# A change to a kernel

A Trainium2 kernel in raw Bass. Each change is traced through the code before it is run; then its result is given, and at the end why.

## The inputs

From the reference program:

~~~python
D_MODEL = 1024
BATCH = 1
SEQ = 1024
DEPTH = 2
DEC_BATCH = 1
DEC_SEQ = 32
PAST_LEN = 256
CHUNK = 64
N_AB_LAYERS = (DEPTH + 1) // 2
N_C_LAYERS = DEPTH // 2
A_WIDTH = D_MODEL // 2
B_WIDTH = D_MODEL // 2
B_GROUPS = 8
B_HEAD_DIM = B_WIDTH // B_GROUPS
GMLP_CHUNK = 128
CONV_A_WIDTH = 31
C_WIDTH = D_MODEL
CONV_C_WIDTH = 3
D_FF = 2816
CONV_F_WIDTH = 3
EPS = 1e-6
kernel_name = "hybrid_streaming_conv_gmlp_encoder_step"
_drawn_inputs = setup_inputs
def setup_inputs(seed: int = 0) -> dict:
    key = jax.random.key(seed)
    ks = jax.random.split(key, 24)
    nrm = jax.random.normal
    f32 = jnp.float32
    d = D_MODEL
    return {
        "x_prompt": nrm(ks[0], (BATCH, SEQ, d), f32),
        "x_sample": nrm(ks[1], (DEC_BATCH, DEC_SEQ, d), f32),
        "state_conv_a": 0.5 * nrm(ks[2], (N_AB_LAYERS, DEC_BATCH, CONV_A_WIDTH - 1, A_WIDTH), f32),
        "state_conv_c": nrm(ks[3], (N_C_LAYERS, DEC_BATCH, CONV_C_WIDTH - 1, C_WIDTH), f32),
        "state_ffn": nrm(ks[4], (DEPTH, DEC_BATCH, CONV_F_WIDTH - 1, D_FF), f32),
        "norm_mix": 1.0 + 0.05 * nrm(ks[5], (DEPTH, d), f32),
        "norm_ffn": 1.0 + 0.05 * nrm(ks[6], (DEPTH, d), f32),
        "norm_final": 1.0 + 0.05 * nrm(ks[7], (d,), f32),
        "w_in_ab": nrm(ks[8], (N_AB_LAYERS, d, 2 * A_WIDTH + 2 * B_WIDTH), f32) * d ** -0.5,
        "conv_a_w": nrm(ks[9], (N_AB_LAYERS, CONV_A_WIDTH, A_WIDTH), f32) * CONV_A_WIDTH ** -0.5,
        "conv_a_b": 0.02 * nrm(ks[10], (N_AB_LAYERS, A_WIDTH), f32),
        "ln_a_g": 1.0 + 0.05 * nrm(ks[11], (N_AB_LAYERS, A_WIDTH), f32),
        "ln_a_b": 0.02 * nrm(ks[12], (N_AB_LAYERS, A_WIDTH), f32),
        "ln_v_g": 1.0 + 0.05 * nrm(ks[13], (N_AB_LAYERS, B_WIDTH), f32),
        "ln_v_b": 0.02 * nrm(ks[14], (N_AB_LAYERS, B_WIDTH), f32),
        "ws_b": nrm(ks[15], (N_AB_LAYERS, B_GROUPS, GMLP_CHUNK, GMLP_CHUNK), f32) * GMLP_CHUNK ** -0.5,
        "bs_b": 1.0 + 0.05 * nrm(ks[16], (N_AB_LAYERS, B_GROUPS, GMLP_CHUNK), f32),
        "w_out_ab": nrm(ks[17], (N_AB_LAYERS, A_WIDTH + B_WIDTH, d), f32) * (A_WIDTH + B_WIDTH) ** -0.5,
        "w_in_c": nrm(ks[18], (N_C_LAYERS, d, 3 * C_WIDTH), f32) * d ** -0.5,
        "conv_c_w": nrm(ks[19], (N_C_LAYERS, CONV_C_WIDTH, C_WIDTH), f32) * CONV_C_WIDTH ** -0.5,
        "w_out_c": nrm(ks[20], (N_C_LAYERS, C_WIDTH, d), f32) * C_WIDTH ** -0.5,
        "w_up": nrm(ks[21], (DEPTH, d, 2 * D_FF), f32) * d ** -0.5,
        "conv_f_w": nrm(ks[22], (DEPTH, CONV_F_WIDTH, D_FF), f32) * CONV_F_WIDTH ** -0.5,
        "w_down": nrm(ks[23], (DEPTH, D_FF, d), f32) * D_FF ** -0.5,
    }
def setup_inputs(seed=0):
    import zlib
    import numpy as np
    out = dict(_drawn_inputs(seed))
    spreads = {}
    factors = {'conv_a_b': 2.819, 'ln_a_b': 5.895, 'ln_v_b': 3.01}
    for name, (base, spread) in spreads.items():
        noise = np.random.default_rng([zlib.crc32(name.encode()), seed]).standard_normal(out[name].shape)
        drawn = base * np.exp(spread * noise) if base else spread * noise
        out[name] = __import__('jax').numpy.asarray(drawn.astype(out[name].dtype))
    for name, factor in factors.items():
        out[name] = (out[name] * factor).astype(out[name].dtype)
    return out
~~~

## The kernel

This version passes the check below. Parts that the changes do not touch are left out, as marked.

~~~python
import numpy as np
import concourse.bass as bass
from concourse import mybir
from contextlib import ExitStack
F32 = mybir.dt.float32
F32R = mybir.dt.float32r
ALU = mybir.AluOpType
ACT = mybir.ActivationFunctionType
P = 128
D = 1024
SEQ = 1024
DEC = 32
DFF = 2816
AW = 512
TAPS_A = 31
EPS = 1e-6
KD = D // P
SAMPLE = SEQ + 2
COLS = 1062
CH = COLS // 3
ROW_TILES = 9
# ... lines 22 to 24 left out
HA = TAPS_A - 1
A_COLS = HA + SEQ + HA + DEC
AO_COLS = A_COLS - HA
AO_SAMPLE = SEQ + HA
POOL_TAPS = 10
DVE_TAPS = TAPS_A - POOL_TAPS
_SIZES = [("gain", 5 * KD), ("conv_a_w", 4 * TAPS_A), ("conv_a_b", 4), ("ln_a_g", 4), ("ln_a_b", 4),
# ... lines 32 to 39 left out
AB_SLABS = 24
JOB_A = [0, 2, 4, 14]
JOB_V = [6, 7, 9, 11]
JOB_VT = [8, 10, 12, 13]
JOB_S = [16, 18, 20, 22]
# ... lines 45 to 51 stand in the diff
C_JOBS = 56
JOB0 = [0, AB_JOBS, AB_JOBS + FF_JOBS, AB_JOBS + FF_JOBS + C_JOBS]
SLAB0 = [0, AB_SLABS, AB_SLABS + FF_SLABS, AB_SLABS + FF_SLABS + C_SLABS]
N_SLABS = AB_SLABS + 2 * FF_SLABS + C_SLABS
N_JOBS = JOB0[3] + FF_JOBS
def _jobs_after_slab():
    after = []
# ... lines 59 to 63 left out
    after += [JOB_DOWN_B + 2 * (s + 1) for s in range(4)]
    after += [JOB_DOWN_A + 2 * (s + 1) for s in range(4)]
# ... lines 66 to 76 left out
def evacuated(job):
    return job + 1 if isinstance(job, int) and job < JOB_V[0] else job - 7
# ... lines 79 to 82 left out
def build(nc, x_in, slabs, consts_in, mix_in, bs_in, lnv_in, y_out, a_state, c_state, f_state, v_out):
    with ExitStack() as ctx:
        def sb(name, cols, dt=F32):
            return ctx.enter_context(nc.sbuf_tensor(name, [P, cols], dt))
        def sem(name):
            return ctx.enter_context(nc.semaphore(name))
# ... lines 89 to 100 left out
        ident = sb("ident", P)
# ... lines 102 to 109 left out
        rstd = sb("rstd", ROW_TILES)
        neg_mean = sb("neg_mean", ROW_TILES)
# ... lines 112 to 116 left out
        psum = ctx.enter_context(nc.psum_tensor("psum", [P, 8, 512], F32))
        def cst(name, at, n=1):
            return const[:, bass.ds(OFF[name] + at, n)]
        x_t = x[:].rearrange("p (m n) -> p m n", m=KD)
        hi_t = xg_hi[:].rearrange("p (m n) -> p m n", m=KD)
# ... lines 122 to 133 left out
        tmp = [work[:, 4 * A_COLS + i * COLS:4 * A_COLS + (i + 1) * COLS] for i in range(2)]
        at = 4 * A_COLS + 2 * COLS
        tap_prod = [sumsq[:, 0:AO_COLS], work[:, at:at + AO_COLS]]
        conv_acc = psum[:, 6:8, :].rearrange("p a b -> p (a b)")
        first_square = [work[:, m * COLS:(m + 1) * COLS] for m in range(KD)]
# ... lines 139 to 150 left out
        x_loaded = [sem(f"x_loaded{m}") for m in range(KD)]
# ... lines 152 to 157 left out
        tile_done = sem("tile_done")
        tile_evacuated = sem("tile_evacuated")
        xg_hi_ready = sem("xg_hi_ready")
        xg_ready = sem("xg_ready")
        square_ready = sem("square_ready")
# ... lines 163 to 176 left out
        glu_written = sem("glu_written")
        a_tap = sem("a_tap")
        a_tap_product = sem("a_tap_product")
        a_pool_sum = sem("a_pool_sum")
        a_conv_done = sem("a_conv_done")
        a_acc_s = sem("a_acc_s")
# ... lines 183 to 185 left out
        ln_spread = sem("ln_spread")
        ln_copied = sem("ln_copied")
# ... lines 188 to 190 left out
        row_stats = sem("row_stats")
# ... lines 192 to 194 left out
        neg_mean_ready = sem("neg_mean_ready")
# ... lines 196 to 206 left out
        def _(sp):
            def load_slab(n, slot):
                sp.dma_start(raw[:, slot * SLAB:(slot + 1) * SLAB],
                             slabs[bass.ds(n, 1), :, :].rearrange("s p n -> p (s n)")).then_inc(raw_loaded[slot], 16)
            def load_slabs(first, end):
                for n in range(first, end):
                    sp.wait_ge(weights_ready, n - 1)
                    load_slab(n, n % 2)
# ... lines 215 to 223 stand in the diff
            load_slabs(2, 4)
            sp.wait_ge(xg_ready, KD)
            sp.wait_ge(squares_summed, sums_before(1))
            sp.dma_start(mix_w, mix_in.rearrange("p (g i) -> p g i", g=8)).then_inc(mix_loaded, 16)
# ... lines 228 to 233 left out
            sp.wait_ge(tile_evacuated, evacuated(JOB_S[3]))
            sp.wait_ge(v_stored, 16)
            sp.wait_ge(a_conv_done, 6)
            load_x(0)
            load_x(1)
# ... lines 239 to 248 left out
            sp.wait_ge(glu_written, 20)
# ... lines 250 to 258 left out
            for m in range(KD):
# ... lines 260 to 263 left out
                sp.dma_start(y_out[m * P:(m + 1) * P, :], x_t[:, m, :]).then_inc(stored, 16)
            sp.wait_ge(stored, 16 * (3 + KD))
        @block.tensor
        def _(pe):
            def split_product(out, w_at, slot, hi, lo, start, stop):
                s = slice(slot * SLAB + w_at * P, slot * SLAB + (w_at + 1) * P)
                nc.tensor.matmul(out, w_hi[:, s], hi, start=start, stop=False)
                nc.tensor.matmul(out, w_hi[:, s], lo, start=False, stop=False)
                return nc.tensor.matmul(out, w_lo[:, s], hi, start=False, stop=stop)
# ... lines 273 to 278 stand in the diff
                        last = split_product(bank(pset, c), k, slot, hi_t[:, k, cols], lo_t[:, k, cols],
                                             k == 0, k == KD - 1)
                return last
            def banks_free(job):
                if isinstance(job, int) and JOB_V[0] <= job - 2 <= JOB_VT[3]:
                    pe.wait_ge(v_evacuated, job - 2 - JOB_V[0] + 1)
                elif not isinstance(job, int) or job >= 2:
                    pe.wait_ge(tile_evacuated, evacuated(job - 2))
            def up_job(job, slab, pset, slot, fresh=None):
                banks_free(job)
                pe.wait_ge(weights_ready, slab + 1)
                if fresh is None:
                    up_part(pset, slot, range(KD)).then_inc(tile_done, 1)
                else:
                    for k in range(KD):
                        pe.wait_ge(xg_ready, KD * fresh + k + 1)
                        last = up_part(pset, slot, [k])
                    last.then_inc(tile_done, 1)
            def down_jobs(job, slab, acts, act0, n_k, pset, slot, between=None):
                pe.wait_ge(weights_ready, slab + 1)
                for m in range(8 // n_k):
                    banks_free(job + m)
                    for k in range(n_k):
# ... lines 302 to 305 left out
                        for c in range(3):
                            cols = slice(c * CH, (c + 1) * CH)
                            last = split_product(bank((pset + m) % 2, c), m * n_k + k, slot,
                                                 ah_t[:, act0 + k, cols], al_t[:, act0 + k, cols],
                                                 k == 0, k == n_k - 1)
                    last.then_inc(tile_done, 1)
            def rms_stats(p, tail):
                pe.wait_ge(squares_summed, sums_before(p + 1))
                if p == 0:
                    nc.tensor.matmul(psum[0:DEC, tail, CH + 20:CH + 21], sumsq[:, SAMPLE:SAMPLE + DEC],
                                     ones[:, 0:1], start=True, stop=True)
                for t in range(ROW_TILES):
                    last = nc.tensor.matmul(psum[:, tail, CH + 2 + t:CH + 3 + t], sumsq[:, t * P:(t + 1) * P],
                                            ones[:, 0:1], start=True, stop=True)
                last.then_inc(stats_ready, 1)
            def rms_spread(p, tail):
                pe.wait_ge(r_col_ready, p + 1)
                for t in range(ROW_TILES):
                    n = min(P, COLS - t * P)
                    out = psum[:, 6 + t // 4, (t % 4) * P:(t % 4 + 1) * P] if t < 8 else \
                        psum[:, tail, CH + 30:CH + 30 + n]
                    last = nc.tensor.matmul(out, r_col[:, t:t + 1].to_broadcast([P, P]), ident[:, 0:n],
                                            start=True, stop=True)
                last.then_inc(r_spread, 1)
# ... lines 330 to 342 stand in the diff
                pe.wait_ge(v_evacuated, JOB_V[c] - JOB_V[0] + 1)
                banks_free(job)
                for t in range(8):
                    nc.tensor.transpose(psum[:, s + t // 4, (t % 4) * P:(t % 4 + 1) * P],
                                        tmp[c % 2][:, t * P:(t + 1) * P], ident[:])
                nc.tensor.transpose(psum[0:DEC, s + 2, 0:P], tmp[c % 2][:, SAMPLE:SAMPLE + DEC],
                                    ident[:]).then_inc(tile_done, 1)
            def mix(c):
# ... lines 351 to 353 left out
                for h in range(2):
# ... lines 355 to 362 left out
                    nc.tensor.matmul(psum[rows, s + 2, 0:DEC], v_rows[0:DEC, 8, 64 * g:64 * g + 64],
                                     mix_w[0:DEC, g, 0:DEC], start=True, stop=True)
                    last = nc.tensor.matmul(psum[rows, s + 2, DEC + P:2 * DEC + P], ones[0:DEC, :],
                                            mix_w[0:DEC, g, 0:DEC], start=True, stop=True)
                last.then_inc(tile_done, 1)
            def a_rows(t):
                if t == 0:
                    pe.wait_ge(a_conv_done, 8)
                if t >= 2:
                    pe.wait_ge(row_stats, ROW_TILES + t - 1)
                n = P if t < 8 else DEC
                at_col = t * P if t < 8 else AO_SAMPLE
                for c in range(4):
# ... lines 376 to 400 stand in the diff
            for q in range(4):
                up_job(2 + q, 2 + q, q % 2, q % 2)
            up_job(6, 6, 0, 0)
            up_job(7, 7, 1, 1)
# ... lines 405 to 412 left out
            pe.wait_ge(v_ready, ROW_TILES)
            pe.wait_ge(mask_set, 1)
            for c in range(4):
                mix(c)
                up_job(JOB_S[c] + 1, 12 + c, 1, c % 2)
# ... lines 418 to 424 stand in the diff
                job, slab, act = JOB0[p], SLAB0[p], ACT0[p]
                s0 = job % 2
                phase_start(p)
                up_job(job + 2, slab + 2, s0, 0)
                up_job(job + 3, slab + 3, 1 - s0, 1)
                with pe.Fori(0, (FF_BLOCKS - 1) // 2) as i:
                    for q in range(2):
                        j = i * 24 + (job + 4 + 12 * q)
                        s = i * 12 + (slab + 4 + 6 * q)
# ... lines 434 to 437 left out
                j, s = job + FF_JOBS - 8, slab + FF_SLABS - 2
# ... lines 439 to 442 left out
            for half in range(2):
                job, slab = JOB0[2] + 28 * half, SLAB0[2] + 16 * half
# ... lines 445 to 455 left out
        def _(pool):
            nc.gpsimd.memset(ident[:], 0.0).then_inc(consts_made, 1)
# ... lines 458 to 470 left out
            def pool_taps(c, first, end):
                for i in range(first, end):
# ... lines 473 to 475 left out
                    if i == 1:
                        if c >= 2:
                            pool.wait_ge(a_conv_done, 2 * (c - 1))
# ... lines 479 to 482 left out
                    nc.gpsimd.tensor_tensor(pool_sum[c % 2], a, tap_prod[(POOL_TAPS * c + i) % 2],
                                            ALU.add).then_inc(a_pool_sum, 1)
            def row_rstd(n):
                pool.wait_ge(var_ready, n)
                nc.gpsimd.tensor_tensor(rstd[:], var_eps[:], minus_half[:], ALU.pow).then_inc(rstd_ready, 1)
            split_lo(0, 0)
            split_lo(1, 1)
            for m in (1, 2, 3):
                pool.wait_ge(square_ready, m + 1)
                if m > 1:
                    pool.wait_ge(early_sum, m - 1)
                nc.gpsimd.tensor_tensor(sumsq[:, 0:COLS], first_square[0] if m == 1 else sumsq[:, 0:COLS],
                                        first_square[m], ALU.add).then_inc(early_sum, 1)
            r_of_frames(0)
            split_lo(2, 0)
            for slot in range(2, 19):
                split_lo(slot + 1, (slot + 1) % 2)
                for c, first, end in A_PLAN.get(slot, ()):
# ... lines 501 to 507 stand in the diff
                split_lo(i * 2 + 21, 1)
                split_lo(i * 2 + 22, 0)
            split_lo(25, 1)
            for p in (1, 2, 3):
# ... lines 512 to 518 left out
            for n, m in enumerate(POOL_Y):
                pool.wait_ge(x_scaled, n + 1)
                pool.wait_ge(r_ready, 10)
                nc.gpsimd.tensor_tensor(x_t[:, m, :], x_t[:, m, :], r_rows[:], ALU.mult).then_inc(y_ready_pool, 1)
        @block.scalar
        def _(act):
            def split_hi(n, slot, after):
                act.wait_ge(raw_loaded[slot], n * 8 + (16 - 8 * slot))
                if after is not None:
                    act.wait_ge(tile_done, after)
                s = slice(slot * SLAB, (slot + 1) * SLAB)
                nc.scalar.activation(w_hi[:, s], raw[:, s], ACT.Copy).then_inc(weights_hi, 1)
# ... lines 531 to 547 stand in the diff
                        act.wait_ge(squares_summed, sums_before(p) + m - 2)
                    out = square[m % 2]
                nc.scalar.activation(out, x_t[:, m, :], ACT.Square).then_inc(square_ready, 1)
                if p == 4 and m in POOL_Y:
                    act.wait_ge(square_ready, KD * p + m + 1)
                    nc.scalar.activation(x_t[:, m, :], x_t[:, m, :], ACT.Identity,
                                         scale=cst("gain", p * KD + m)).then_inc(x_scaled, 1)
            def hidden_hi(a, par, slot):
                act.wait_ge(product_done, a + 1)
                nc.scalar.activation(ah_t[:, slot, :], prod[par], ACT.Copy).then_inc(act_hi_ready, 1)
# ... lines 558 to 560 left out
            def tap_products(c, first, end):
                for i in range(first, end):
                    if i == 0:
                        act.wait_ge(glu_written, 4 * (c + 2))
                    n = POOL_TAPS - 1
                    used = n * c - 1 if i == 0 else n * c if i == 1 else n * c + max(1, i - 2)
                    if used > 0:
                        act.wait_ge(a_pool_sum, used)
                    k = DVE_TAPS + i
                    nc.scalar.activation(tap_prod[(POOL_TAPS * c + i) % 2], a_in[c][:, k:k + AO_COLS], ACT.Identity,
                                         scale=cst("conv_a_w", c * TAPS_A + k)).then_inc(a_tap_product, 1)
# ... lines 572 to 584 stand in the diff
                act.wait_ge(tile_done, job + 1)
                if c == 0:
                    act.wait_ge(glu_written, 16)
                if c >= 2:
                    act.wait_ge(tile_done, JOB_VT[c - 2] + 1)
                nc.scalar.activation(tmp[c % 2].rearrange("p (c n) -> p c n", c=3),
                                     psum[:, 3 * (job % 2):3 * (job % 2) + 3, 0:CH],
                                     ACT.Copy).then_inc(v_evacuated, 1)
            def v_rows_out_of_psum(c):
                job = JOB_VT[c]
                s = 3 * (job % 2)
                act.wait_ge(tile_done, job + 1)
                nc.scalar.activation(v_rows[:, 0:8, c * P:(c + 1) * P],
                                     psum[:, s:s + 2, :].rearrange("p a (b f) -> p (a b) f", f=P), ACT.Copy)
                nc.scalar.activation(v_rows[0:DEC, 8, c * P:(c + 1) * P], psum[0:DEC, s + 2, 0:P],
                                     ACT.Copy).then_inc(v_evacuated, 1)
            def v_norm():
                act.wait_ge(neg_mean_ready, 1)
                for t in reversed(range(ROW_TILES)):
                    n = P if t < 8 else DEC
                    nc.scalar.activation(v_rows[0:n, t, :], v_rows[0:n, t, :], ACT.Identity,
                                         scale=rstd[0:n, t:t + 1],
                                         bias=neg_mean[0:n, t:t + 1]).then_inc(v_ready, 1)
# ... lines 608 to 628 stand in the diff
                if slot in (13, 14, 15, 16):
                    b_hi(slot - 13)
                for c, first, end in A_PLAN.get(slot, ()):
# ... lines 632 to 646 stand in the diff
                                     ACT.Copy).then_inc(act_hi_ready, 1)
            for s in range(4):
                hi(21 + s)
                for m in (2 * s, 2 * s + 1):
                    make_xg(1, m, JOB_DOWN_A + m)
            def last_down(p, job, slab):
                hi(slab + 1)
                for m in range(4):
                    make_xg(p + 1, m, job + m)
                hi(slab + 2)
                for m in range(4, 8):
                    make_xg(p + 1, m, job + m)
            def ffn(p):
                job, slab, a0, t0 = JOB0[p], SLAB0[p], ACT0[p], CONV0[p]
# ... lines 661 to 678 left out
            for half in range(2):
                job, slab, a0 = JOB0[2] + 28 * half, SLAB0[2] + 16 * half, ACT0[2] + 4 * half
# ... lines 681 to 694 left out
        def _(dve):
# ... lines 696 to 699 left out
            def times_r(job, pset, out):
                dve.wait_ge(tile_done, job + 1)
                dve.tensor_tensor(cols3(out), tile3(pset), r_3, ALU.mult).then_inc(tile_evacuated, 1)
            def sum_squares(p, m):
                dve.wait_ge(square_ready, KD * p + m + 1)
# ... lines 705 to 710 left out
                dve.scalar_tensor_tensor(lo_t[:, m, :], x_t[:, m, :], cst("gain", p * KD + m),
                                         hi_t[:, m, :].bitcast(F32), ALU.mult,
                                         ALU.subtract).then_inc(xg_ready, 1)
            def clear_pad():
                dve.memset(sumsq[:, COLS:ROW_TILES * P], 0.0).then_inc(pad_cleared, 1)
            def add_down(job, pset, m, loaded=None):
                if loaded is not None:
                    dve.wait_ge(x_loaded[m], loaded)
                dve.wait_ge(tile_done, job + 1)
                dve.wait_ge(tile_evacuated, evacuated(job - 1))
                dve.tensor_tensor(cols3(x_t[:, m, :]), tile3(pset), cols3(x_t[:, m, :]),
                                  ALU.add).then_inc(tile_evacuated, 1)
# ... lines 723 to 734 left out
            def rms(p, tail):
                dve.wait_ge(stats_ready, p + 1)
                dve.tensor_scalar(mean_sq[:], psum[:, tail, CH + 2:CH + 2 + ROW_TILES], 1.0 / D, EPS, ALU.mult,
                                  ALU.add).then_inc(mean_sq_ready, 1)
                dve.wait_ge(r_spread, p + 1)
                dve.tensor_copy(r_rows[:, 0:1024], psum[:, 6:8, :].rearrange("p a b -> p (a b)")).then_inc(r_ready, 1)
                dve.tensor_copy(r_rows[:, 1024:COLS],
                                psum[:, tail, CH + 30:CH + 30 + COLS - 1024]).then_inc(r_ready, 1)
                dve.wait_ge(r_ready, 2 * (p + 1))
            def conv3(t, par, w_at, w_name, state_at, state_name, new, new_at):
                g = conv_in[par]
                last_frames = g[:, 992:1060].rearrange("p (a b) -> p a b", b=34)[:, :, 32:34]
                dve.tensor_scalar(new[:, bass.ds(new_at, 4)].rearrange("p (a b) -> p a b", a=2), last_frames,
                                  1.0, None, ALU.mult).then_inc(state_saved, 1)
                dve.tensor_scalar(g[:, SAMPLE:SAMPLE + 2], cst(state_name, state_at, 2), 1.0, None,
                                  ALU.mult).then_inc(history_set, 1)
                dve.wait_ge(history_set, t + 1)
                dve.tensor_scalar(conv_out[par], g[:, 0:COLS], cst(w_name, w_at), None,
                                  ALU.mult).then_inc(conv_tap, 1)
                for k in (1, 2):
                    dve.wait_ge(conv_tap, t * 3 + k)
                    dve.scalar_tensor_tensor(conv_out[par], g[:, k:k + COLS], cst(w_name, w_at + k), conv_out[par],
                                             ALU.mult, ALU.add).then_inc(conv_tap, 1)
# ... lines 758 to 767 left out
            for m in range(5, KD):
                dve.wait_ge(square_ready, m + 1)
                if m > 5:
                    dve.wait_ge(squares_summed, m - 5)
                dve.tensor_tensor(first_square[4], first_square[4], first_square[m],
                                  ALU.add).then_inc(squares_summed, 1)
            dve.wait_ge(squares_summed, 3)
            dve.wait_ge(early_sum, 3)
            dve.tensor_tensor(sumsq[:, 0:COLS], sumsq[:, 0:COLS], first_square[4],
                              ALU.add).then_inc(squares_summed, 1)
            dve.wait_ge(squares_summed, sums_before(1))
            for c in range(4):
                dve.memset(a_in[c][:, 0:HA], 0.0).then_inc(glu_written, 1)
# ... lines 781 to 806 stand in the diff
                    part = pool_sum[c % 2]
# ... lines 808 to 813 stand in the diff
                dve.tensor_tensor(a[:, HA:HA + SEQ], tmp[0][:, 0:SEQ], tmp[1][:, 0:SEQ],
                                  ALU.mult).then_inc(glu_written, 1)
                dve.tensor_tensor(a[:, A_COLS - DEC:A_COLS], tmp[0][:, SAMPLE:SAMPLE + DEC],
                                  tmp[1][:, SAMPLE:SAMPLE + DEC], ALU.mult).then_inc(glu_written, 1)
                dve.tensor_copy(a[:, HA + SEQ:HA + SEQ + HA], cst("state_a", c * HA, HA)).then_inc(glu_written, 1)
                dve.wait_ge(glu_written, 4 + 4 * c + 3)
                last_frames = a[:, 992:A_COLS].rearrange("p (a b) -> p a b", b=62)[:, :, 32:62]
                dve.tensor_copy(new_a[:, c * 2 * HA:(c + 1) * 2 * HA].rearrange("p (a b) -> p a b", a=2),
                                last_frames).then_inc(glu_written, 1)
            mv_t = mv[:].rearrange("p (t s) -> p t s", s=2)
            def row_moment(seen, t, rows):
                n = P if t < 8 else DEC
                dve.bn_stats(bn[0:n, 6 * t:6 * t + 6], rows).then_inc(row_stats, 1)
                dve.wait_ge(row_stats, seen + 1)
                dve.bn_aggr(mv[0:n, 2 * t:2 * t + 2], bn[0:n, 6 * t:6 * t + 6]).then_inc(row_moments, 1)
            def neg_mean_rstd(n):
                dve.wait_ge(rstd_ready, n)
                dve.scalar_tensor_tensor(neg_mean[:], mv_t[:, :, 0], -1.0, rstd[:], ALU.mult,
                                         ALU.mult).then_inc(neg_mean_ready, 1)
            def v_statistics():
# ... lines 834 to 837 left out
                dve.wait_ge(row_moments, ROW_TILES)
                dve.scalar_tensor_tensor(var_eps[:, 0:8], mean_sq[:, 0:8], EPS, mv_t[:, 0:8, 1], ALU.mult, ALU.add)
                dve.scalar_tensor_tensor(var_eps[0:DEC, 8:9], mean_sq_s[0:DEC, :], EPS, mv_t[0:DEC, 8:9, 1],
                                         ALU.mult, ALU.add).then_inc(var_ready, 1)
            def v_sample():
                dve.wait_ge(v_ready, ROW_TILES)
                dve.wait_ge(mix_loaded, 48)
                dve.tensor_tensor(lnv_g, lnv_g, v_rows[0:DEC, 8, :], ALU.mult).then_inc(v_sample_ready, 1)
                dve.wait_ge(v_sample_ready, 1)
                dve.tensor_tensor(lnv_g, lnv_g, lnv_b, ALU.add).then_inc(v_sample_ready, 1)
            def mixed(c):
                s = 3 * (JOB_S[c] % 2)
                g, b = cst("ln_v_g", c), cst("ln_v_b", c)
                dve.wait_ge(tile_done, JOB_S[c] + 1)
                dve.scalar_tensor_tensor(mix_bias[:, 0:P], psum[:, s + 2, DEC:DEC + P], b, mix_b[:, c, :],
                                         ALU.mult, ALU.add).then_inc(mix_bias_ready, 1)
                dve.scalar_tensor_tensor(mix_bias[:, P:P + DEC], psum[:, s + 2, DEC + P:2 * DEC + P], b,
                                         mix_b[:, c, 0:DEC], ALU.mult, ALU.add).then_inc(mix_bias_ready, 1)
                dve.wait_ge(mix_bias_ready, 2 * (c + 1))
                dve.scalar_tensor_tensor(tmp[1][:, 0:SEQ].rearrange("p (n i) -> p n i", i=P),
                                         psum[:, s:s + 2, :].rearrange("p a (b i) -> p (a b) i", i=P), g,
                                         mix_bias[:, 0:P].rearrange("p (a i) -> p a i", a=1).to_broadcast([P, 8, P]),
                                         ALU.mult, ALU.add)
                dve.scalar_tensor_tensor(tmp[1][:, SAMPLE:SAMPLE + DEC], psum[:, s + 2, 0:DEC], g,
                                         mix_bias[:, P:P + DEC], ALU.mult, ALU.add).then_inc(tile_evacuated, 1)
            def gated_b(c):
                job = JOB_S[c] + 1
                times_r(job, job % 2, tmp[0])
                dve.wait_ge(tile_evacuated, evacuated(job))
                dve.tensor_tensor(tmp[0], tmp[0], tmp[1], ALU.mult).then_inc(product_done, 1)
            def b_low(c):
# ... lines 869 to 901 stand in the diff
                dve.wait_ge(a_rows_ready, t + 1)
                row_moment(ROW_TILES + t, t, psum[0:P if t < 8 else DEC, 6 + t % 2, :])
                if t in (3, 7):
                    m = ROWS_FROM + t // 4
# ... lines 906 to 917 stand in the diff
            def a_low(c):
                dve.wait_ge(act_hi_ready, 4 + c + 1)
                dve.tensor_tensor(al_t[:, c, 0:SEQ], a_out[c][:, 0:SEQ], ah_t[:, c, 0:SEQ].bitcast(F32),
# ... lines 921 to 932 stand in the diff
                    dve.memset(g[:, 0:2], 0.0)
            def gate_tile(l, job, pset, t, f, par):
                times_r(job, pset, conv_in[par][:, 2:])
                dve.wait_ge(tile_evacuated, evacuated(job))
                at_f = f + l * FF_TILES
                conv3(t, par, at_f * 3, "conv_f_w", at_f * 2, "state_f", new_f, at_f * 4)
            def up_tile(job, pset, s, par):
                times_r(job, pset, prod[par])
                dve.wait_ge(tile_evacuated, evacuated(job))
                dve.wait_ge(silu_done, s + 1)
                dve.tensor_tensor(prod[par], prod[par], factor[par], ALU.mult).then_inc(product_done, 1)
# ... lines 944 to 975 left out
            def c_tile(job, c):
# ... lines 977 to 980 left out
                dve.wait_ge(tile_evacuated, evacuated(job + 1))
                dve.tensor_tensor(conv_in[par][:, 2:], factor[par], prod[par], ALU.mult).then_inc(factor_ready, 1)
# ... lines 983 to 985 left out
                dve.wait_ge(tile_evacuated, evacuated(job + 2))
                dve.wait_ge(conv_tap, 3 * (CONV0[p] + c + 1))
                dve.tensor_tensor(prod[par], prod[par], conv_out[par], ALU.mult).then_inc(product_done, 1)
            for half in range(2):
# ... lines 990 to 995 left out
                for m in range(KD):
                    add_down(job + 12 + m, (s0 + m) % 2, m)
                    if m == 0:
                        hidden_lo(ACT0[p] + 4 * half + 3, 1, 3)
                if half == 0:
                    for m in range(KD):
                        add_down(job + 20 + m, (s0 + m) % 2, m)
                else:
                    last_down(p, job + 20, s0)
            ffn(3)
            rms(4, 0)
            for m in (m for m in range(KD) if m not in POOL_Y):
# ... lines 1008 to 1016 stand in the diff
        lead = a.reshape(-1, a.shape[-1] // P, P)
        return lead.transpose(2, 1, 0).reshape(P, -1)
    i = {k: np.asarray(v) for k, v in inputs.items()}
    xt = np.zeros((D, COLS), np.float32)
    xt[:, 0:SEQ] = i["x_prompt"][0].T
# ... lines 1022 to 1097 left out
~~~

## The check

Each version is built for the chip and then run in the instruction-level simulator with its race detector on. The run must end, and the outputs must be finite and agree with the reference within bounds. A version can fail by a data race, a semaphore race, a deadlock, NaN or inf, wrong values, a read of memory that it has not written, or a refusal by the build. The simulator fills memory that was never written with NaN and refuses most reads of bytes that still belong to an earlier tile. The race detector takes semaphore waits and drains, with what follows from them, as order. Queue order serves between TensorE's matmuls and transposes, except in the row-tile case below; on another engine it does not order a compute instruction's write after an earlier compute instruction's read, whatever the distance. It also counts as data races, when nothing orders them, two engines on one PSUM bank and 32-partition quadrant, reads included; two matmuls from different row tiles of one tiling mode into one bank and quadrant; and two Pool instructions in which different Q7 cores both read or both write the same 16 partitions, the cores being counted from each operand's start partition. A wait on an engine's compute instruction covers its earlier compute instructions. Most reads of SBUF or PSUM bytes last written under another tensor's name are refused, padding included.

## Change 1, to the kernel above

~~~diff
--- before.py
+++ after.py
@@ -45,7 +45,8 @@
 JOB_DOWN_B = 24
 JOB_DOWN_A = 32
 AB_JOBS = 40
-ROWS_FROM = 4
+ROWS_FROM = 2
+SPREAD_STEP = 13
 FF_SLABS = 6 * FF_BLOCKS
 FF_JOBS = 12 * FF_BLOCKS
 C_SLABS = 32
@@ -215,9 +216,8 @@
             def load_x(m):
                 sp.dma_start(x_t[:, m, :], x_in[m * P:(m + 1) * P, :]).then_inc(x_loaded[m], 16)
             load_slab(0, 0)
-            load_x(0)
             sp.dma_start(const[:], consts_in).then_inc(const_loaded, 16)
-            for m in range(1, KD):
+            for m in range(KD):
                 load_x(m)
                 if m == 2:
                     load_slab(1, 1)
@@ -273,6 +273,7 @@
             def bank(pset, c):
                 return psum[:, 3 * pset + c, 0:CH]
             def up_part(pset, slot, ks):
+                last = None
                 for k in ks:
                     for c in range(3):
                         cols = slice(c * CH, (c + 1) * CH)
@@ -330,13 +331,15 @@
             def phase_start(p):
                 job, slab = JOB0[p], SLAB0[p]
                 a, b = job % 2, (job + 1) % 2
+                early, late = (4, 7) if p == 0 else (0, 5)
                 up_job(job, slab, a, slab % 2, fresh=p)
-                rms_stats(p, 3 * a)
                 banks_free(job + 1)
                 pe.wait_ge(weights_ready, slab + 2)
-                up_part(b, (slab + 1) % 2, range(0, 5))
+                up_part(b, (slab + 1) % 2, range(0, early))
+                rms_stats(p, 3 * a)
+                up_part(b, (slab + 1) % 2, range(early, late))
                 rms_spread(p, 3 * a)
-                up_part(b, (slab + 1) % 2, range(5, KD)).then_inc(tile_done, 1)
+                up_part(b, (slab + 1) % 2, range(late, KD)).then_inc(tile_done, 1)
             def turn_v(c):
                 job = JOB_VT[c]
                 s = 3 * (job % 2)
@@ -376,25 +379,28 @@
                     last = nc.tensor.transpose(psum[0:n, 6 + t % 2, c * P:(c + 1) * P],
                                                a_out[c][:, at_col:at_col + n], ident[:])
                 last.then_inc(a_rows_ready, 1)
-            def spread_ln(job):
-                pe.wait_ge(neg_mean_ready, 2)
-                pe.wait_ge(row_stats, 2 * ROW_TILES)
-                pe.wait_ge(tile_evacuated, evacuated(job))
-                for col, b0, tail in ((rstd, 6, 0), (neg_mean, 0, DEC)):
-                    for t in range(ROW_TILES):
-                        k = P if t < 8 else DEC
-                        out = psum[:, b0 + t // 4, (t % 4) * P:(t % 4 + 1) * P] if t < 8 else \
-                            psum[:, 2, tail:tail + DEC]
-                        last = nc.tensor.matmul(out, col[0:k, t:t + 1].to_broadcast([k, P]), ident[0:k, 0:k],
-                                                start=True, stop=True)
-                    last.then_inc(ln_spread, 1)
+            def spread_ln(n, col, b0):
+                if n == 0:
+                    pe.wait_ge(neg_mean_ready, 2)
+                    pe.wait_ge(row_stats, 2 * ROW_TILES)
+                else:
+                    pe.wait_ge(ln_copied, 1)
+                for t in range(ROW_TILES):
+                    k = P if t < 8 else DEC
+                    out = psum[:, 6 + t // 4, (t % 4) * P:(t % 4 + 1) * P] if t < 8 else \
+                        psum[:, b0, CH + 2:CH + 2 + DEC]
+                    last = nc.tensor.matmul(out, col[0:k, t:t + 1].to_broadcast([k, P]), ident[0:k, 0:k],
+                                            start=True, stop=True)
+                last.then_inc(ln_spread, 1)
             def a_statistics(first):
                 def between(m, k):
                     step = 4 * (first + m - ROWS_FROM) + k
                     if 0 <= step < ROW_TILES:
                         a_rows(step)
-                    if step == 13:
-                        spread_ln(JOB_DOWN_B + 6)
+                    if step == SPREAD_STEP:
+                        spread_ln(0, rstd, 0)
+                    if step == SPREAD_STEP + 4:
+                        spread_ln(1, neg_mean, 3)
                 return between
             pe.wait_ge(consts_made, 4)
             phase_start(0)
@@ -418,7 +424,6 @@
             for s in range(4):
                 down_jobs(JOB_DOWN_B + 2 * s, 16 + s, 0 if s == 0 else None, 0, 4, 0, s % 2,
                           between=a_statistics(2 * s))
-            pe.wait_ge(ln_copied, 2)
             for s in range(4):
                 down_jobs(JOB_DOWN_A + 2 * s, 20 + s, 4 if s == 0 else None, 0, 4, 0, s % 2)
             def ffn(p):
@@ -501,7 +506,7 @@
                     pool_taps(c, first, end)
                 if slot == 10:
                     row_rstd(1)
-                if slot == 16 + (ROWS_FROM + 2) // 2 - 1:
+                if slot == 16 + (ROWS_FROM + 2) // 2:
                     row_rstd(2)
             split_lo(20, 0)
             with pool.Fori(0, 2) as i:
@@ -531,17 +536,14 @@
             def hi(n):
                 if n < N_SLABS:
                     split_hi(n, n % 2, AFTER[n - 2] if n >= 2 else None)
-            def make_xg(p, m, job=None):
-                if job is None:
-                    act.wait_ge(x_loaded[m], 16)
-                else:
-                    act.wait_ge(tile_evacuated, evacuated(job))
+            def xg_high(p, m):
+                nc.scalar.activation(hi_t[:, m, :], x_t[:, m, :], ACT.Identity,
+                                     scale=cst("gain", p * KD + m)).then_inc(xg_hi_ready, 1)
+            def make_xg(p, m, job):
+                act.wait_ge(tile_evacuated, evacuated(job))
                 if p < 4:
-                    nc.scalar.activation(hi_t[:, m, :], x_t[:, m, :], ACT.Identity,
-                                         scale=cst("gain", p * KD + m)).then_inc(xg_hi_ready, 1)
-                if p == 0:
-                    out = first_square[m]
-                elif m == 0:
+                    xg_high(p, m)
+                if m == 0:
                     out = sumsq[:, 0:COLS]
                 else:
                     if m >= 3:
@@ -572,13 +574,22 @@
             def sigmoid_gate(c):
                 act.wait_ge(tile_evacuated, evacuated(JOB_A[c] + 1))
                 nc.scalar.activation(tmp[1], tmp[1], ACT.Sigmoid).then_inc(sigmoid_done, 1)
+            def first_squares(*tiles):
+                for m in tiles:
+                    nc.scalar.activation(first_square[m], x_t[:, m, :], ACT.Square).then_inc(square_ready, 1)
+            hi(0)
             act.wait_ge(const_loaded, 16)
-            hi(0)
-            make_xg(0, 0)
-            make_xg(0, 1)
-            hi(1)
-            for m in range(2, KD):
-                make_xg(0, m)
+            for m in range(KD):
+                act.wait_ge(x_loaded[m], 16)
+                xg_high(0, m)
+                if m == 0:
+                    first_squares(0)
+                if m == 2:
+                    first_squares(1)
+                    hi(1)
+                if m == 3:
+                    first_squares(2)
+            first_squares(*range(3, KD))
             hi(2)
             def v_out_of_psum(c):
                 job = JOB_V[c]
@@ -608,21 +619,17 @@
             def b_hi(c):
                 act.wait_ge(product_done, c + 1)
                 nc.scalar.activation(ah_t[:, c, :], tmp[0], ACT.Copy).then_inc(act_hi_ready, 1)
-            for slot in range(2, 20):
+            for slot in range(2, 19):
+                if slot in (7, 8, 9, 10):
+                    v_out_of_psum(slot - 7)
+                if slot == 10:
+                    v_rows_out_of_psum(2)
                 hi(slot + 1)
                 if slot in (2, 4, 6):
                     sigmoid_gate(slot // 2 - 1)
-                if slot == 7:
-                    v_out_of_psum(0)
-                if slot == 8:
-                    v_out_of_psum(1)
-                    v_rows_out_of_psum(0)
-                if slot == 9:
-                    v_out_of_psum(2)
-                    v_rows_out_of_psum(1)
+                if slot in (8, 9):
+                    v_rows_out_of_psum(slot - 8)
                 if slot == 10:
-                    v_out_of_psum(3)
-                    v_rows_out_of_psum(2)
                     v_rows_out_of_psum(3)
                 if slot == 12:
                     sigmoid_gate(3)
@@ -632,15 +639,21 @@
                     tap_products(c, first, end)
                 if slot == 10:
                     v_norm()
-            for n, (dst, b0, tail) in enumerate(((tap_prod[0], 6, 0), (tap_prod[1], 0, DEC))):
-                act.wait_ge(ln_spread, 2)
-                nc.scalar.activation(dst[:, 0:SEQ], psum[:, b0:b0 + 2, :].rearrange("p a b -> p (a b)"), ACT.Copy)
-                nc.scalar.activation(dst[:, AO_SAMPLE:AO_SAMPLE + DEC], psum[:, 2, tail:tail + DEC],
+            def ln_out_of_psum(n, b0):
+                dst = tap_prod[n]
+                act.wait_ge(ln_spread, n + 1)
+                nc.scalar.activation(dst[:, 0:SEQ], psum[:, 6:8, :].rearrange("p a b -> p (a b)"), ACT.Copy)
+                nc.scalar.activation(dst[:, AO_SAMPLE:AO_SAMPLE + DEC], psum[:, b0, CH + 2:CH + 2 + DEC],
                                      ACT.Copy).then_inc(ln_copied, 1)
+            ln_out_of_psum(0, 0)
+            hi(20)
+            ln_out_of_psum(1, 3)
             for c in range(4):
                 act.wait_ge(a_normed, c + 1)
                 nc.scalar.activation(a_out[c], a_out[c], ACT.Silu, scale=cst("ln_a_g", c),
                                      bias=cst("ln_a_b", c)).then_inc(product_done, 1)
+            act.wait_ge(tile_done, JOB_DOWN_A)
+            for c in range(4):
                 act.wait_ge(product_done, 4 + c + 1)
                 nc.scalar.activation(ah_t[:, c, 0:SEQ], a_out[c][:, 0:SEQ], ACT.Copy)
                 nc.scalar.activation(ah_t[:, c, SAMPLE:SAMPLE + DEC], a_out[c][:, AO_SAMPLE:AO_SAMPLE + DEC],
@@ -781,26 +794,24 @@
             dve.wait_ge(stats_ready, 1)
             dve.tensor_scalar(mean_sq_s[0:DEC, :], psum[0:DEC, 0, CH + 20:CH + 21], 1.0 / D, EPS, ALU.mult, ALU.add)
             rms(0, 0)
-            taps_done = [0, 0, 0, 0]
-            def taps(c, upto):
+            def tap(c, k):
                 acc_s = conv_s[:, c * DEC:(c + 1) * DEC]
-                for k in range(taps_done[c], min(upto, DVE_TAPS)):
+                if k < DVE_TAPS:
                     w = cst("conv_a_w", c * TAPS_A + k)
                     src, src_s = a_in[c][:, k:k + SEQ], a_in[c][:, AO_SAMPLE + k:AO_SAMPLE + k + DEC]
-                    if k == 0:
-                        dve.wait_ge(glu_written, 4 * (c + 2))
-                        if c:
-                            dve.wait_ge(a_conv_done, 2 * c)
-                        b = cst("conv_a_b", c)
-                        dve.tensor_scalar(conv_acc, src, w, b, ALU.mult, ALU.add).then_inc(a_tap, 1)
-                        dve.tensor_scalar(acc_s, src_s, w, b, ALU.mult, ALU.add).then_inc(a_acc_s, 1)
-                    else:
-                        dve.wait_ge(a_tap, DVE_TAPS * c + k)
-                        dve.scalar_tensor_tensor(conv_acc, src, w, conv_acc, ALU.mult, ALU.add).then_inc(a_tap, 1)
-                        dve.wait_ge(a_acc_s, DVE_TAPS * c + k)
-                        dve.scalar_tensor_tensor(acc_s, src_s, w, acc_s, ALU.mult, ALU.add).then_inc(a_acc_s, 1)
-                taps_done[c] = min(upto, DVE_TAPS)
-                if upto > DVE_TAPS:
+                if k == 0:
+                    dve.wait_ge(glu_written, 4 * (c + 2))
+                    if c:
+                        dve.wait_ge(a_conv_done, 2 * c)
+                    b = cst("conv_a_b", c)
+                    dve.tensor_scalar(conv_acc, src, w, b, ALU.mult, ALU.add).then_inc(a_tap, 1)
+                    dve.tensor_scalar(acc_s, src_s, w, b, ALU.mult, ALU.add).then_inc(a_acc_s, 1)
+                elif k < DVE_TAPS:
+                    dve.wait_ge(a_tap, DVE_TAPS * c + k)
+                    dve.scalar_tensor_tensor(conv_acc, src, w, conv_acc, ALU.mult, ALU.add).then_inc(a_tap, 1)
+                    dve.wait_ge(a_acc_s, DVE_TAPS * c + k)
+                    dve.scalar_tensor_tensor(acc_s, src_s, w, acc_s, ALU.mult, ALU.add).then_inc(a_acc_s, 1)
+                else:
                     dve.wait_ge(a_tap, DVE_TAPS * (c + 1))
                     dve.wait_ge(a_acc_s, DVE_TAPS * (c + 1))
                     dve.wait_ge(a_pool_sum, (POOL_TAPS - 1) * (c + 1))
@@ -808,6 +819,9 @@
                     dve.tensor_tensor(a_out[c][:, 0:SEQ], conv_acc, part[:, 0:SEQ], ALU.add).then_inc(a_conv_done, 1)
                     dve.tensor_tensor(a_out[c][:, AO_SAMPLE:AO_SAMPLE + DEC], acc_s,
                                       part[:, AO_SAMPLE:AO_SAMPLE + DEC], ALU.add).then_inc(a_conv_done, 1)
+            def taps(first, end):
+                for step in range(first, end):
+                    tap(step // (DVE_TAPS + 1), step % (DVE_TAPS + 1))
             def glu(c):
                 a = a_in[c]
                 dve.wait_ge(sigmoid_done, c + 1)
@@ -869,33 +883,43 @@
                 dve.wait_ge(act_hi_ready, c + 1)
                 dve.tensor_tensor(al_t[:, c, :], tmp[0], ah_t[:, c, :].bitcast(F32),
                                   ALU.subtract).then_inc(act_ready, 1)
-            all_taps = DVE_TAPS + 1
-            for c in range(3):
-                times_r(2 * c, 0, tmp[0])
-                if c:
-                    taps(c - 1, 9)
-                times_r(2 * c + 1, 1, tmp[1])
-                if c:
-                    taps(c - 1, 11)
-                glu(c)
-                taps(c - 1, all_taps) if c else None
-                taps(c, 3)
+            times_r(0, 0, tmp[0])
+            times_r(1, 1, tmp[1])
+            glu(0)
+            taps(0, 3)
+            times_r(2, 0, tmp[0])
+            taps(3, 9)
+            times_r(3, 1, tmp[1])
+            taps(9, 11)
+            glu(1)
+            taps(11, 14)
+            times_r(4, 0, tmp[0])
+            taps(14, 20)
+            times_r(5, 1, tmp[1])
+            taps(20, 22)
+            glu(2)
             dve.wait_ge(mix_loaded, 48)
             dve.memset(mix_w[64:P, :, 0:64], 0.0).then_inc(mask_set, 1)
-            taps(2, 18)
+            taps(22, 51)
             v_statistics()
-            taps(2, 19)
+            taps(51, 53)
             neg_mean_rstd(1)
-            taps(2, all_taps)
             times_r(14, 0, tmp[0])
+            taps(53, 58)
             v_sample()
             times_r(15, 1, tmp[1])
+            taps(58, 60)
             glu(3)
+            step = 60
             for c in range(4):
                 mixed(c)
-                taps(3, [6, 12, 17, all_taps][c])
+                taps(step, step + 6)
                 gated_b(c)
+                if c < 3:
+                    taps(step + 6, step + 7)
                 b_low(c)
+                step += 7
+            taps(step - 1, 4 * (DVE_TAPS + 1))
             for m in range(ROWS_FROM):
                 add_down(JOB_DOWN_B + m, m % 2, m, loaded=32)
             for t in range(ROW_TILES):
@@ -906,12 +930,11 @@
                     add_down(JOB_DOWN_B + m, m % 2, m, loaded=32)
             dve.wait_ge(row_moments, 2 * ROW_TILES)
             dve.tensor_scalar(var_eps[:], mv_t[:, :, 1], EPS, None, ALU.add).then_inc(var_ready, 1)
-            add_down(JOB_DOWN_B + 6, 0, 6, loaded=32)
             neg_mean_rstd(2)
-            add_down(JOB_DOWN_B + 7, 1, 7, loaded=32)
-            def a_norm(c):
+            def a_scale(c):
                 dve.wait_ge(ln_copied, 1)
                 dve.tensor_tensor(a_out[c], a_out[c], tap_prod[0], ALU.mult).then_inc(a_scaled, 1)
+            def a_shift(c):
                 dve.wait_ge(a_scaled, c + 1)
                 dve.wait_ge(ln_copied, 2)
                 dve.tensor_tensor(a_out[c], a_out[c], tap_prod[1], ALU.add).then_inc(a_normed, 1)
@@ -921,12 +944,18 @@
                                   ALU.subtract)
                 dve.tensor_tensor(al_t[:, c, SAMPLE:SAMPLE + DEC], a_out[c][:, AO_SAMPLE:AO_SAMPLE + DEC],
                                   ah_t[:, c, SAMPLE:SAMPLE + DEC].bitcast(F32), ALU.subtract).then_inc(act_ready, 1)
-            a_norm(0)
-            a_norm(1)
+            add_down(JOB_DOWN_B + 4, 0, 4, loaded=32)
+            add_down(JOB_DOWN_B + 5, 1, 5, loaded=32)
+            a_scale(0)
+            a_scale(1)
+            a_scale(2)
+            add_down(JOB_DOWN_B + 6, 0, 6, loaded=32)
+            a_scale(3)
+            for c in range(4):
+                a_shift(c)
+            add_down(JOB_DOWN_B + 7, 1, 7, loaded=32)
             for c in range(4):
                 a_low(c)
-                if c < 2:
-                    a_norm(c + 2)
             last_down(0, JOB_DOWN_A, 0)
             def clear_history():
                 for g in conv_in:
@@ -1008,9 +1037,9 @@
                 dve.scalar_tensor_tensor(x_t[:, m, :], x_t[:, m, :], cst("gain", 4 * KD + m), r_rows[:],
                                          ALU.mult, ALU.mult).then_inc(y_ready, 1)
 POOL_Y = [3, 6]
-A_PLAN = {2: [(0, 0, 3)], 3: [(0, 3, 6)], 4: [(0, 6, 9)], 5: [(0, 9, 10), (1, 0, 2)], 6: [(1, 2, 5)],
-          7: [(1, 5, 8)], 8: [(1, 8, 10), (2, 0, 1)], 9: [(2, 1, 4)], 10: [(2, 4, 7)], 11: [(2, 7, 10)],
-          12: [(3, 0, 2)], 13: [(3, 2, 5)], 14: [(3, 5, 8)], 15: [(3, 8, 10)]}
+A_PLAN = {2: [(0, 0, 3)], 3: [(0, 3, 6)], 4: [(0, 6, 9)], 5: [(0, 9, 10), (1, 0, 3)], 6: [(1, 3, 6)],
+          7: [(1, 6, 9)], 8: [(1, 9, 10), (2, 0, 3)], 9: [(2, 3, 6)], 10: [(2, 6, 8)], 11: [(2, 8, 10)],
+          12: [(3, 0, 3)], 13: [(3, 3, 6)], 14: [(3, 6, 9)], 15: [(3, 9, 10)]}
 def _pack(inputs):
     def cols(a):
         a = np.asarray(a)
~~~

### Trace

1. Hunks in order.
- `ROWS_FROM` goes 4 to 2, and `SPREAD_STEP = 13` is new.
- SP loads the constants before x tile 0.
- `up_part` can return None.
- `phase_start` moves `rms_stats` into the second job and splits its k range by `early`/`late`.
- `spread_ln` becomes two calls: both use banks 6 and 7, with a 32-column tail at column 356 of bank 0, then bank 3. Its `tile_evacuated` wait goes.
- `pe.wait_ge(ln_copied, 2)` goes.
- Pool's `row_rstd(2)` slot expression changes.
- ACT: `xg_high`, `make_xg` and `first_squares` are restructured, the V evacuations are reordered, and the slot loop ends at 18. `ln_out_of_psum` and a separate `hi(20)` follow, with a `JOB_DOWN_A` wait before the hidden copies.
- DVE: `taps` is flattened to steps 0..87, the stage-A statistics and add_down order change, and `a_norm` is split in two.
- `A_PLAN` is redistributed.

2. SP and ACT start. `hi(0)` needs only slab 0. SP then loads the constants, x 0 to 2, slab 1 and the rest. ACT takes `xg_high(0, m)` behind each `x_loaded[m]`, with `hi(1)` after m = 2. Squares come in order 0, 1, 2, 3..7, so the `square_ready` counts m + 1 used by Pool (m = 1, 2, 3) and DVE (m = 5..7) still name the right tiles. No ACT wait here depends on DVE or Pool, so no cycle forms.

3. `phase_start`. For p = 0, job 1 does k 0..3, then the statistics, k 4..6, the spread, and k 7. For p ≥ 1, `range(0, 0)` returns None, which is unused. The last `range(late, KD)` is never empty, so `.then_inc` has an instruction. The statistics write the tail of bank 3a after `banks_free` of that pset's previous job, and `rms` on DVE reads it behind `stats_ready`. The spread follows `r_col_ready`. This closes on the printed lines.

4. Do the reordered V evacuations deadlock? PE waits on `v_evacuated` as job − 6 + 1, so ACT must serve jobs 6..13 in order.
- Slot 7 gives job 6.
- Slot 8 gives job 7, then `v_rows` job 8.
- Slot 9 gives 9, then 10.
- Slot 10 gives 11, 12, then `hi(11)` and 13.

The order is kept. `v_out_of_psum(2)` needs job 9, which uses slab 8; `hi(8)` ran in slot 7. Job 11 uses slab 9, from slot 8. The early `v_out_of_psum(0)` waits for `glu_written` 16, that is `glu(2)`, which needs `sigmoid_gate(2)` from slot 6. No cycle.

5. Flattened taps, with 22 steps per tile. Step 21 combines tile 0 and waits `a_pool_sum` 9, whose last product is in slot 5, `(0, 9, 10)`. Slot 5 then has `(1, 0, 3)`, which waits `glu_written` 12, and `glu(1)` precedes step 11 on DVE. Step 43 needs slot 8 and step 65 slot 11, both reachable. Step 66 (tile 3, k = 0) needs `glu_written` 20 from `glu(3)` after step 59 and `a_conv_done` 6 from step 65. In the last loop step runs 60, 67, 74, 81, 88: taps(81, 87), then taps(87, 88) for the tile 3 combine. Every step is executed once. Pool's i == 1 wait of `a_conv_done` 4 for c = 3 is met by step 43.

6. Row statistics with `ROWS_FROM = 2`. Steps 0..8 fall at m = 2, k = 0 up to m = 4, k = 0. `a_rows(8)` waits `row_stats` 16, from t = 6. Job 28 (m = 4) waits for `evacuated(26)` = 19, from add_down 2 after t = 3. Job 29 waits for `evacuated(27)` = 20, from add_down 3 after t = 7. Pool's slot 16 + 4 // 2 = 18 is the same number as before. `hi(19)` precedes it and needs tiles through job 27, by `JOB_DOWN_B + 2 * (s + 1)` = 28 for slab 17. No deadlock shows.

7. First spread. `SPREAD_STEP` 13 = 4 * (5 − 2) + 1, so it runs in job 29 (m = 5) with k = 1, pset 1, banks 3 to 5. `spread_ln(0, rstd, 0)` waits `neg_mean_ready` 2 and `row_stats` 18. It then writes banks 6 and 7, and for t = 8 `psum[:, b0, CH + 2:CH + 2 + DEC]`, that is bank 0, all 128 partitions.

Who else is in bank 0? Job 28 (m = 4) used pset 0, and its reader is `add_down(JOB_DOWN_B + 4, 0, 4, loaded=32)`. On DVE that stands after `neg_mean_rstd(2)`, the instruction whose increment releases PE. Before reading, add_down waits `x_loaded`, `tile_done` 29 and `tile_evacuated` 20. `tile_done` 29 comes from job 28's last matmul, before the spread; 20 is add_down 3. Neither covers the spread.

PE's latest eviction wait is `banks_free(29)`, 20, which does not cover add_down 4 (21). So the PE write in bank 0 and the DVE read of bank 0 are unordered. The columns differ (356..387 against 0..353), but the Trainium skill's PSUM page says two engines in one bank and quadrant collide even at disjoint columns. The removed `pe.wait_ge(tile_evacuated, evacuated(job))` was what ordered such an access.

8. Does ACT's copy meet the same bank? `ln_out_of_psum(0, 0)` waits `ln_spread` 1 and reads bank 0 from column 356. PE goes on to job 30 (m = 6, pset 0). `banks_free(30)` waits only 21, DVE's add_down 4; k = 0 then writes bank 0. The wait on `ln_copied` 1 comes only at step 17 (m = 6, k = 1). So the k = 0 matmuls race ACT's read of bank 0.

The second spread writes the bank 3 tail at m = 6, while add_down 5 reads banks 3 to 5 with no wait between them. Afterwards job 31, k = 0, writes bank 3 against `ln_out_of_psum(1, 3)`; the removed `ln_copied` 2 wait stood only before `JOB_DOWN_A`, so it would not have covered this.

9. Lines 302 to 305 are left out, so the exact place of the `between` call in the k loop is unseen. Wherever it stands in that body, the first spread occurs inside job 29 after job 28's `tile_done`. A PE wait there for add_down 4 would have made the old explicit wait on `evacuated(job)` partly redundant, and nothing printed suggests one.

10. Later parts. `hi(20)` waits for job 29, which PE completes after the first spread, so ACT is not stuck. The hidden copies wait `tile_done` 32, so `ah_t` is no longer read by the B jobs. `a_shift` orders behind `a_scaled` and `ln_copied` 2. Banks 6 and 7 are reused by the second spread behind `ln_copied` 1.

11. Weighing: no deadlock, illegal operand or unwritten read was found. The faults are the shared-bank accesses around the two spreads, first PE's rstd tail in bank 0 against add_down 4. Both are released by or ready at the same `neg_mean_ready` increment, so no schedule orders them. The values would probably be right, since columns are disjoint, but the race detector counts banks. The forecast is a PSUM bank conflict.

Verdict before the run: it fails with a data race (chance of passing: 6 in 100).

### Result

The version failed with a data race.

~~~text
PsumBankConflict: PSUM bank conflict (core 0): PE WRITE(psum) and the earlier DVE READ(psum) both use PSUM bank 0, partitions 0-31, and nothing orders them: the earlier instruction is DVE instruction #300 and engine PE is only synchronized with DVE instructions through #299.
Prior Instruction I-9356 : DVE TensorTensor wait:S[tile_evacuated]>=20 out=[dt.float32@x_set+4248:[[8496, 128], [1, 1062]]] in=[dt.float32@psum_set:[[4096, 128], [512, 3], [1, 354]], dt.float32@x_set+4248:[[8496, 128], [1, 1062]]] op=AluOpType.add  update:S[tile_evacuated]++1
Current Instruction I-1776 :  PE Matmult out=[dt.float32@psum_set+356:[[4096, 128], [1, 32]]] in=[dt.float32@ident_set:[[128, 32], [1, 32]], dt.float32@rstd_set+8:[[9, 32], [0, 128]]] start_tensor_calc=True stop_tensor_calc=True tile_size=(32, 128) tile_position=(0, 0)  update:S[ln_spread]++1
~~~

## Trying a fix

Steps 7 and 8 found this: I-1776 is the `rstd` tail into bank 0, I-9356 is `add_down` 4. PE needs count 21 before it, 22 before bank 3's tail, and `ln_copied` 1 and 2 before jobs 30 and 31 reuse those banks.

~~~diff
--- before.py
+++ after.py
@@ -286,4 +286,6 @@
                 elif not isinstance(job, int) or job >= 2:
                     pe.wait_ge(tile_evacuated, evacuated(job - 2))
+                if isinstance(job, int) and job in (JOB_DOWN_B + 6, JOB_DOWN_B + 7):
+                    pe.wait_ge(ln_copied, job - JOB_DOWN_B - 5)
             def up_job(job, slab, pset, slot, fresh=None):
                 banks_free(job)
@@ -386,4 +388,5 @@
                 else:
                     pe.wait_ge(ln_copied, 1)
+                pe.wait_ge(tile_evacuated, evacuated(JOB_DOWN_B + 4 + n))
                 for t in range(ROW_TILES):
                     k = P if t < 8 else DEC
~~~

Each tail is now written after DVE's read of its bank, and ACT's copy ends before the next job enters. Counts 21 and 22 come from `add_down` 4 and 5, which need only jobs 28 and 29. `ln_copied` 1 needs the first spread; 2 needs `hi(20)`, whose count is job 29's, and the second spread in job 30. No printed cycle results. The new risk is an SP wait in left-out lines before slab 20, or another hidden fault. Chance of passing: 86 in 100.

The patched version passed the check.

The run confirms that the waits remove the reported conflict and that no other fault shows in the simulator; the patched version was not run on a chip. The patch cures the fault and gives up the start of jobs 30 and 31 beside ACT's tail copies. "which need only jobs 28 and 29" is false: `add_down` 4 and 5 also wait for `x_loaded` 32 and the preceding `tile_evacuated` count. The second spread's waits were not tested alone.

## Why change 1 failed

The deciding rule is from the check and the Trainium skill's PSUM page: accesses by two engines to one bank and quadrant need order between them, even at disjoint columns. Before the change, PE waited for job 30's eviction before both spreads, and for both copies before `JOB_DOWN_A`.

A chip can meet the same fault: when the accesses overlap in time, the page reports `PSUM_COLLISION`, status 1004 and colliding reads that mostly return wrong data.

The trace in hindsight. The forecast was right. Step 7 decided it, naming the exact pair and the missing wait.

One sentence of step 11 is false: "The values would probably be right, since columns are disjoint". The PSUM page reports that accesses at disjoint columns of one bank and quadrant collide all the same, and that colliding reads mostly return wrong data, so disjoint columns do not make the values safe on a chip.

The failing run stopped before it could test step 8's further races. The patched version orders those accesses: the second spread waits for evacuated(29) = 22, and `banks_free` waits for `ln_copied` 1 and 2 before the k loops of jobs 30 and 31, so that order does not rest on where `between` is called.

Step 3's "This closes on the printed lines" claims too much: no printed line raises `r_col_ready`, and the body of `r_of_frames` is left out. Step 4's slab numbers for jobs 9 and 11 rest on left-out lines. Step 9 guessed about unprinted waits, which the result settles: no wait for `add_down` 4 stands before the first spread.

To carry over. When a change moves a matmul into spare columns of a PSUM bank or drops its eviction wait, find the accesses of other engines, reads and writes alike, to that whole bank and quadrant, and check that semaphore waits, direct or through another engine, order each of them before or after the matmul; then check the next matmul into the bank against the reader of the spare columns in the same way.
